# Coarser staging of the S5 side stream, with paired PSUM banks for the S5 outputs and a new pacing rate

A Trainium2 kernel in Tile, reviewed for correctness before it was run.

## The reference

~~~python
import math
import jax, jax.numpy as jnp
from jax import lax
import numpy as np
D_MODEL = 1024
BATCH = 1
SEQ = 1024
DEPTH = 1
DEC_BATCH = 8
DEC_SEQ = 8
PAST_LEN = 8192
PAGE_SIZE = 128
SSD_EXPAND = 2
SSD_WIDTH = SSD_EXPAND * D_MODEL
SSD_HEAD_DIM = 64
SSD_HEADS = SSD_WIDTH // SSD_HEAD_DIM
SSD_GROUPS = 8
SSD_HEADS_PER_GROUP = SSD_HEADS // SSD_GROUPS
SSD_STATE = 128
SSD_CONV = 4
SSD_CHUNK = 128
SSD_CONV_DIM = SSD_WIDTH + 2 * SSD_GROUPS * SSD_STATE
S5_WIDTH = D_MODEL
S5_GROUP_SIZE = 16
S5_GROUPS = S5_WIDTH // S5_GROUP_SIZE
S5_STATE = 64
DT_MIN = 0.001
DT_MAX = 0.1
NORM_EPS = 1e-6
PROJ_SIZES = (SSD_WIDTH, SSD_CONV_DIM, SSD_HEADS, S5_WIDTH, S5_WIDTH, D_MODEL, D_MODEL)
PROJ_DIM = sum(PROJ_SIZES)
kernel_name = 'hybrid_ssd_s5_gated_decode_step'
def rmsnorm(x, w):
    xf = x.astype(jnp.float32)
    xf = xf * lax.rsqrt(jnp.mean(xf * xf, axis=-1, keepdims=True) + NORM_EPS)
    return (xf * w.astype(jnp.float32)).astype(x.dtype)
def causal_conv(xbc, conv_state, w, b):
    full = jnp.concatenate([conv_state.astype(xbc.dtype), xbc], axis=1)
    y = lax.conv_general_dilated(full, w.astype(xbc.dtype)[:, None, :], window_strides=(1,),
                                 padding='VALID', dimension_numbers=('NWC', 'WIO', 'NWC'),
                                 feature_group_count=xbc.shape[-1])
    return y + b.astype(xbc.dtype), full[:, -(SSD_CONV - 1):]
def ssd_chunked(x, dt, A, B, C, init_state):
    b, L = x.shape[0], x.shape[1]
    G, R, P, N = SSD_GROUPS, SSD_HEADS_PER_GROUP, SSD_HEAD_DIM, SSD_STATE
    Q = min(SSD_CHUNK, L)
    nc = -(-L // Q)
    pad = nc * Q - L
    X = x.astype(jnp.float32) * dt[..., None]
    dA = dt * A
    Bf = B.astype(jnp.float32)
    Cf = C.astype(jnp.float32)
    if pad:
        X = jnp.pad(X, ((0, 0), (0, pad), (0, 0), (0, 0)))
        dA = jnp.pad(dA, ((0, 0), (0, pad), (0, 0)))
        Bf = jnp.pad(Bf, ((0, 0), (0, pad), (0, 0), (0, 0)))
        Cf = jnp.pad(Cf, ((0, 0), (0, pad), (0, 0), (0, 0)))
    X = X.reshape(b, nc, Q, G, R, P)
    dA = dA.reshape(b, nc, Q, G, R).transpose(0, 3, 4, 1, 2)
    Bc = Bf.reshape(b, nc, Q, G, N)
    Cc = Cf.reshape(b, nc, Q, G, N)
    A_cs = jnp.cumsum(dA, axis=-1)
    causal = jnp.tril(jnp.ones((Q, Q), dtype=bool))
    Lmat = jnp.exp(jnp.where(causal, A_cs[..., :, None] - A_cs[..., None, :], -jnp.inf))
    CB = jnp.einsum('bclgn,bcsgn->bgcls', Cc, Bc)
    Y_diag = jnp.einsum('bgcls,bgrcls,bcsgrp->bclgrp', CB, Lmat, X)
    decay_states = jnp.exp(A_cs[..., -1:] - A_cs)
    states = jnp.einsum('bclgn,bgrcl,bclgrp->bcgrpn', Bc, decay_states, X)
    s0 = init_state.astype(jnp.float32).reshape(b, 1, G, R, P, N)
    states = jnp.concatenate([s0, states], axis=1)
    cz = jnp.cumsum(jnp.pad(A_cs[..., -1], ((0, 0), (0, 0), (0, 0), (1, 0))), axis=-1)
    causal_c = jnp.tril(jnp.ones((nc + 1, nc + 1), dtype=bool))
    decay_chunk = jnp.exp(jnp.where(causal_c, cz[..., :, None] - cz[..., None, :], -jnp.inf))
    new_states = jnp.einsum('bgrzc,bcgrpn->bzgrpn', decay_chunk, states)
    Y_off = jnp.einsum('bclgn,bcgrpn,bgrcl->bclgrp', Cc, new_states[:, :-1], jnp.exp(A_cs))
    Y = (Y_diag + Y_off).reshape(b, nc * Q, SSD_HEADS, P)[:, :L]
    return Y, new_states[:, -1].reshape(b, SSD_HEADS, P, N)
def s5_scan(u, lam_re, lam_im, log_dt, B_re, B_im, C_re, C_im, D, s0_re, s0_im):
    b, L = u.shape[0], u.shape[1]
    f32 = jnp.float32
    lam = lax.complex(lam_re.astype(f32), lam_im.astype(f32))
    step = jnp.exp(log_dt.astype(f32))[:, None]
    A_bar = jnp.exp(lam * step)
    B_bar = ((A_bar - 1.0) / lam)[..., None] * lax.complex(B_re.astype(f32), B_im.astype(f32))
    uf = u.astype(f32)
    Bu = jnp.einsum('gpk,blgk->blgp', B_bar, uf.reshape(b, L, S5_GROUPS, S5_GROUP_SIZE))
    s0 = lax.complex(s0_re.astype(f32), s0_im.astype(f32))
    Bu = Bu.at[:, 0].add(A_bar * s0)
    A_seq = jnp.broadcast_to(A_bar, Bu.shape)
    def combine(e1, e2):
        a1, b1 = e1
        a2, b2 = e2
        return a2 * a1, a2 * b1 + b2
    _, states = lax.associative_scan(combine, (A_seq, Bu), axis=1)
    Cmat = lax.complex(C_re.astype(f32), C_im.astype(f32))
    y = jnp.einsum('gkp,blgp->blgk', Cmat, states).real.reshape(b, L, S5_WIDTH) + D.astype(f32) * uf
    final = states[:, -1]
    return y.astype(u.dtype), final.real, final.imag
def hybrid_layer(x, conv0, ssm0, re0, im0, norm_w, w_in, conv_w, conv_b, dt_bias, A_log, D_ssd,
                 ssd_norm_w, w_down_ssd, lam_re, lam_im, log_dt, B_re, B_im, C_re, C_im, D_s5,
                 w_glu, b_glu, w_down_s5, w_out):
    b, L = x.shape[0], x.shape[1]
    h = rmsnorm(x, norm_w)
    proj = h @ w_in.astype(h.dtype)
    splits = [int(i) for i in np.cumsum(PROJ_SIZES)[:-1]]
    z_ssd, xbc, dt_raw, u5, z5, g_a, g_b = jnp.split(proj, splits, axis=-1)
    xbc, new_conv = causal_conv(xbc, conv0, conv_w, conv_b)
    xbc = jax.nn.silu(xbc)
    xs, Bs, Cs = jnp.split(xbc, [SSD_WIDTH, SSD_WIDTH + SSD_GROUPS * SSD_STATE], axis=-1)
    xs = xs.reshape(b, L, SSD_HEADS, SSD_HEAD_DIM)
    Bs = Bs.reshape(b, L, SSD_GROUPS, SSD_STATE)
    Cs = Cs.reshape(b, L, SSD_GROUPS, SSD_STATE)
    dt = jax.nn.softplus(dt_raw.astype(jnp.float32) + dt_bias.astype(jnp.float32))
    A = -jnp.exp(A_log.astype(jnp.float32))
    y_ssd, new_ssm = ssd_chunked(xs, dt, A, Bs, Cs, ssm0)
    y_ssd = y_ssd + D_ssd.astype(jnp.float32)[:, None] * xs.astype(jnp.float32)
    yz = (y_ssd.reshape(b, L, SSD_WIDTH) * jax.nn.silu(z_ssd.astype(jnp.float32)))
    yz = yz.reshape(b, L, SSD_GROUPS, SSD_WIDTH // SSD_GROUPS)
    yz = yz * lax.rsqrt(jnp.mean(yz * yz, axis=-1, keepdims=True) + NORM_EPS)
    yz = (yz.reshape(b, L, SSD_WIDTH) * ssd_norm_w.astype(jnp.float32)).astype(x.dtype)
    y_a = yz @ w_down_ssd.astype(x.dtype)
    y5, new_re, new_im = s5_scan(u5, lam_re, lam_im, log_dt, B_re, B_im, C_re, C_im, D_s5, re0, im0)
    y5 = jax.nn.gelu(y5)
    y5 = y5 * jax.nn.sigmoid(y5 @ w_glu.astype(y5.dtype) + b_glu.astype(y5.dtype))
    y5 = y5 * jax.nn.silu(z5)
    y_b = y5 @ w_down_s5.astype(x.dtype)
    mix = jax.nn.sigmoid(g_a) * y_a + jax.nn.sigmoid(g_b) * y_b
    out = x + mix @ w_out.astype(x.dtype)
    return out, new_conv, new_ssm, new_re, new_im
def setup_inputs(seed: int = 0) -> dict:
    key = jax.random.key(seed)
    ks = iter(jax.random.split(key, 40))
    f32 = jnp.float32
    def nrm(shape, scale):
        return jax.random.normal(next(ks), shape, f32) * scale
    def unif(shape, lo, hi):
        return jax.random.uniform(next(ks), shape, f32, lo, hi)
    dt0 = jnp.exp(unif((DEPTH, SSD_HEADS), math.log(DT_MIN), math.log(DT_MAX)))
    return {
        'x_prompt': nrm((BATCH, SEQ, D_MODEL), 1.0),
        'x_sample': nrm((DEC_BATCH, DEC_SEQ, D_MODEL), 1.0),
        'state_conv': nrm((DEPTH, DEC_BATCH, SSD_CONV - 1, SSD_CONV_DIM), 1.0),
        'state_ssm': nrm((DEPTH, DEC_BATCH, SSD_HEADS, SSD_HEAD_DIM, SSD_STATE), 0.5),
        'state_s5_re': nrm((DEPTH, DEC_BATCH, S5_GROUPS, S5_STATE), 0.3),
        'state_s5_im': nrm((DEPTH, DEC_BATCH, S5_GROUPS, S5_STATE), 0.3),
        'norm_w': 1.0 + nrm((DEPTH, D_MODEL), 0.02),
        'w_in': nrm((DEPTH, D_MODEL, PROJ_DIM), D_MODEL ** -0.5),
        'conv_w': nrm((DEPTH, SSD_CONV, SSD_CONV_DIM), SSD_CONV ** -0.5),
        'conv_b': nrm((DEPTH, SSD_CONV_DIM), 0.02),
        'dt_bias': dt0 + jnp.log(-jnp.expm1(-dt0)),
        'A_log': jnp.log(unif((DEPTH, SSD_HEADS), 1.0, 16.0)),
        'D_ssd': 1.0 + nrm((DEPTH, SSD_HEADS), 0.02),
        'ssd_norm_w': 1.0 + nrm((DEPTH, SSD_WIDTH), 0.02),
        'w_down_ssd': nrm((DEPTH, SSD_WIDTH, D_MODEL), SSD_WIDTH ** -0.5),
        'lam_re': -0.5 + nrm((DEPTH, S5_GROUPS, S5_STATE), 0.01),
        'lam_im': math.pi * jnp.arange(S5_STATE, dtype=f32) + nrm((DEPTH, S5_GROUPS, S5_STATE), 0.01),
        'log_dt': unif((DEPTH, S5_GROUPS), math.log(DT_MIN), math.log(DT_MAX)),
        'B_re': nrm((DEPTH, S5_GROUPS, S5_STATE, S5_GROUP_SIZE), (2 * S5_GROUP_SIZE) ** -0.5),
        'B_im': nrm((DEPTH, S5_GROUPS, S5_STATE, S5_GROUP_SIZE), (2 * S5_GROUP_SIZE) ** -0.5),
        'C_re': nrm((DEPTH, S5_GROUPS, S5_GROUP_SIZE, S5_STATE), S5_STATE ** -0.5),
        'C_im': nrm((DEPTH, S5_GROUPS, S5_GROUP_SIZE, S5_STATE), S5_STATE ** -0.5),
        'D_s5': nrm((DEPTH, S5_WIDTH), 1.0),
        'w_glu': nrm((DEPTH, S5_WIDTH, S5_WIDTH), S5_WIDTH ** -0.5),
        'b_glu': nrm((DEPTH, S5_WIDTH), 0.02),
        'w_down_s5': nrm((DEPTH, S5_WIDTH, D_MODEL), S5_WIDTH ** -0.5),
        'w_out': nrm((DEPTH, D_MODEL, D_MODEL), D_MODEL ** -0.5),
        'final_norm_w': 1.0 + nrm((D_MODEL,), 0.02),
    }
def reference(x_prompt, x_sample, state_conv, state_ssm, state_s5_re, state_s5_im, norm_w, w_in,
              conv_w, conv_b, dt_bias, A_log, D_ssd, ssd_norm_w, w_down_ssd, lam_re, lam_im, log_dt,
              B_re, B_im, C_re, C_im, D_s5, w_glu, b_glu, w_down_s5, w_out, final_norm_w):
    def run(x, conv0, ssm0, re0, im0):
        convs, ssms, res, ims = [], [], [], []
        for l in range(DEPTH):
            x, c, s, r, i = hybrid_layer(
                x, conv0[l], ssm0[l], re0[l], im0[l], norm_w[l], w_in[l], conv_w[l], conv_b[l],
                dt_bias[l], A_log[l], D_ssd[l], ssd_norm_w[l], w_down_ssd[l], lam_re[l], lam_im[l],
                log_dt[l], B_re[l], B_im[l], C_re[l], C_im[l], D_s5[l], w_glu[l], b_glu[l],
                w_down_s5[l], w_out[l])
            convs.append(c)
            ssms.append(s)
            res.append(r)
            ims.append(i)
        return (rmsnorm(x, final_norm_w), jnp.stack(convs), jnp.stack(ssms),
                jnp.stack(res), jnp.stack(ims))
    bp = x_prompt.shape[0]
    zc = jnp.zeros((DEPTH, bp, SSD_CONV - 1, SSD_CONV_DIM), x_prompt.dtype)
    zs = jnp.zeros((DEPTH, bp, SSD_HEADS, SSD_HEAD_DIM, SSD_STATE), jnp.float32)
    z5 = jnp.zeros((DEPTH, bp, S5_GROUPS, S5_STATE), jnp.float32)
    y_prompt, conv_p, ssm_p, re_p, im_p = run(x_prompt, zc, zs, z5, z5)
    y_sample, conv_s, ssm_s, re_s, im_s = run(x_sample, state_conv, state_ssm, state_s5_re, state_s5_im)
    return (y_prompt, y_sample, conv_p, ssm_p, re_p, im_p, conv_s, ssm_s, re_s, im_s)
_first_inputs = setup_inputs
def setup_inputs(seed=0):
    import zlib
    import numpy as np
    out = dict(_first_inputs(seed))
    spreads = {}
    factors = {}
    for name, (base, spread) in spreads.items():
        noise = np.random.default_rng([zlib.crc32(name.encode()), seed]).standard_normal(out[name].shape)
        drawn = base * np.exp(spread * noise) if base else spread * noise
        out[name] = __import__('jax').numpy.asarray(drawn.astype(out[name].dtype))
    for name, factor in factors.items():
        out[name] = (out[name] * factor).astype(out[name].dtype)
    return out
_narrow_inputs = setup_inputs
def setup_inputs(seed=0):
    out = dict(_narrow_inputs(seed))
    wider = {'D_ssd': 12.0, 'ssd_norm_w': 6.32, 'lam_re': 4.77, 'b_glu': 12.0, 'final_norm_w': 3.5}
    for name, times in wider.items():
        mean = out[name].mean()
        out[name] = (mean + times * (out[name] - mean)).astype(out[name].dtype)
    return out
_drawn_inputs = setup_inputs
def setup_inputs(seed=0):
    import zlib
    import numpy as np
    out = dict(_drawn_inputs(seed))
    spreads = {}
    factors = {'b_glu': 4.568}
    for name, (base, spread) in spreads.items():
        noise = np.random.default_rng([zlib.crc32(name.encode()), seed]).standard_normal(out[name].shape)
        drawn = base * np.exp(spread * noise) if base else spread * noise
        out[name] = __import__('jax').numpy.asarray(drawn.astype(out[name].dtype))
    for name, factor in factors.items():
        out[name] = (out[name] * factor).astype(out[name].dtype)
    return out
~~~

## The kernel before

This version passed the check below.

Parts that the change does not touch are left out, as marked.

~~~python
import math
from contextlib import ExitStack
from itertools import chain
import numpy as np
import concourse.bacc as bacc
import concourse.bass as bass
import concourse.tile as tile
from concourse import mybir
from concourse.bass_utils import run_bass_kernel_spmd
F32 = mybir.dt.float32
F32R = mybir.dt.float32r
I32 = mybir.dt.int32
AF = mybir.ActivationFunctionType
ALU = mybir.AluOpType
MUL, ADD, SUB, MAX, MIN = ALU.mult, ALU.add, ALU.subtract, ALU.max, ALU.min
P = 128
TOK = 1088
BLOCKS = ((0, 512), (512, 288), (800, 288))
HALF, QTR = 544, 272
RAW, SQ = 4, 7
RATE_S5 = 1.57
BEFORE = (0, 0, 0, 0, 0, 0, 1, 1, 1, 1, 1, 1, 1, 1, 1, 1, 1, 1)
BESIDE = (2, 1, 1, 1, 2, 1, 1, 2, 1, 1, 3, 1, 2, 1, 1, 0, 2, 1)
AFTER = (2, 1, 2, 2, 1, 2, 2, 1, 2, 2, 1, 2, 3, 0, 0)
WARM = 8
EPS = 1e-6
NOSYNC = mybir.DependencyInfo(mybir.DependencyClass.NoSync, mybir.DependencyReason.DATA)
NEG = -1e30
STORES = {2: ((0, 2), (2, 4), (4, 6), (6, 8)), 5: ((0, 1), (5, 6), (1, 3), (6, 7), (3, 5), (7, 8))}
W_GLU, W_DS5, W_DSSD, W_OUT = 80, 88, 96, 112
C_ID, C_TRI, C_NEG, C_STRI, C_SNEG, C_SBLK, C_EYE, C_ONE, C_R4, C_S3, C_S4 = 0, 128, 256, 384, 448, 512, 576, 592, 720, 724, 728
NCONST = 760
K_NW, K_CW, K_CB, K_SNW, K_BG, K_DS, K_D5, K_DTB, K_AL, K_FW = 0, 8, 136, 168, 184, 192, 208, 216, 248, 280
NPACK = 288
class Ordered:
    def __init__(self, tc, engine):
        self.tc, self.engine, self.last, self.filler = tc, engine, None, None
        self.every, self.count = 1, 0
    def __getattr__(self, name):
        f = getattr(self.engine, name)
        def call(*args, **kw):
            ins = f(*args, **kw).ins
            if self.last is not None:
                self.tc.add_manual_dep(ins, self.last.name, NOSYNC, reason="order")
            self.last = ins
            self.count += 1
            if self.filler and self.count % self.every == 0:
                filler, self.filler = self.filler, None
                next(filler, None)
                self.filler = filler
        return call
class Kernel:
    def __init__(self, ctx, tc, a):
        self.ctx, self.tc, self.a, self.nc = ctx, tc, a, tc.nc
        self.n = 0
        self.pe = Ordered(tc, tc.nc.tensor)
        self.sync0 = Ordered(tc, tc.nc.sync)
        self.side = []
        self.credit = 0.0
        self.sums = self.s0 = None
    def pool(self, name, side=None, **kw):
        p = self.tc.tile_pool(name=name, bufs=1, side=side, reuse_waits="tile", **kw)
        return p
    def name(self, s):
        self.n += 1
        return f"{s}_{self.n}"
    def t(self, pool, shape, tag, bufs=1, dt=F32):
        return pool.tile(shape, dt, tag=tag, bufs=bufs, name=self.name(tag))
# ... lines 69 to 72 left out
    def psum(self, tag):
        bufs = {"d": 3, "t": 2, "y": 2, "s": 1}[tag]
        return self.pp.tile([P, 512], F32, tag=tag, bufs=bufs, name=self.name("ps" + tag))
# ... lines 76 to 91 left out
    def rsqrt(self, pool, v, shape, tag, V=None):
        for y in self.rsqrt_steps(pool, v, shape, tag, V or self.nc.vector):
            pass
        return y
    def weights(self, idx, sync=None, S=None, V=None, cut=0):
# ... lines 97 to 106 left out
    def split(w, S, V):
        hi, lo, raw = w
        S.copy(hi, raw)
        V.tensor_tensor(lo, raw, hi.bitcast(F32), op=SUB)
    def dense(self, idx, xh, xl, evac, blocks=BLOCKS, w=None, mid=None):
        wh, wl, _ = w or self.weights(idx)
        n = 8
        for bi, (b0, nb) in enumerate(blocks):
            ps = self.psum("d")
            for k in range(n):
                if mid and k == 4:
                    mid()
                for j, (l, m) in enumerate(((wh, xh), (wl, xh), (wh, xl))):
                    self.mm(ps[:, :nb], l[:, k], m[k][:, b0:b0 + nb],
                            start=k == 0 and j == 0, stop=k == n - 1 and j == 2)
            evac(bi, b0, nb, ps[:, :nb])
            yield nb * len(blocks) / TOK if len(blocks) > 1 else 1
    def drive(self, main, rate=0.0):
        for part in main:
            self.credit += next(rate, 1) if hasattr(rate, "__next__") else rate * (part or 1)
            while self.credit >= 1:
                self.credit -= 1
                self.stage()
    def stage(self):
        while self.side:
            try:
                next(self.side[0])
                return True
            except StopIteration:
                self.side.pop(0)
        return False
    def flush(self):
        while self.stage():
            pass
        self.credit = 0.0
    def cmul_steps(self, E, tmp, shape, ore, oim, ar, ai, br, bi, tag="cm"):
# ... lines 143 to 151 left out
    def cmul(self, *args, **kw):
        for _ in self.cmul_steps(*args, **kw):
            pass
    def setup(self):
        nc, ctx = self.nc, self.ctx
        self.cp = ctx.enter_context(self.pool("const", side="left"))
        self.wp = ctx.enter_context(self.pool("weights", side="left"))
        self.sg = ctx.enter_context(self.pool("stage", side="left"))
        self.pp = ctx.enter_context(self.pool("psum", space=bass.MemoryType.PSUM))
        self.dp = ctx.enter_context(self.tc.tile_pool(name="dram", bufs=1, space=bass.MemoryType.DRAM))
        self.cn = self.t(self.cp, [P, NCONST], "cn")
# ... lines 163 to 169 left out
        for nm, sh in (("cs", [32, TOK]), ("yz", [16, P, TOK]), ("ssq", [8, TOK]), ("rs", [8, TOK]),
                       ("dt", [P, TOK]), ("sz5", [8, P, TOK]), ("ta", [8, P, TOK]), ("tb", [8, P, TOK]), ("mb", [8, P, TOK])):
            self.d[nm] = [self.dp.tile(sh[1:], F32, tag=f"{nm}{i}", name=f"d_{nm}{i}") for i in range(sh[0])] \
                if len(sh) == 3 else self.dp.tile(sh, F32, tag=nm, name=f"d_{nm}")
    def zt(self):
        return self.t(self.sg, [P, 512], "zt", 3)
    def norm_in(self, tiles, dst, V, params):
        nc, a, pk = self.nc, self.a, self.pk
        S, G = Ordered(self.tc, nc.scalar), Ordered(self.tc, nc.gpsimd)
# ... lines 179 to 182 left out
        W = HALF // 4
        nw = lambda k: pk[:, K_NW + k:K_NW + k + 1]
        sl = lambda h: slice(HALF * h, HALF * h + HALF)
        part = lambda h, b: slice(HALF * h + QTR * b, HALF * h + QTR * b + QTR)
        def weight(j, cuts=(0, 8)):
            ws[j] = [self.t(self.wp, [P, 8, P], tag, 2, dt) for tag, dt in (("whi", F32R), ("wlo", F32R), ("raw", F32))]
            for k in zip(cuts, cuts[1:]):
                sync.dma_start(ws[j][2][:, slice(*k)], a["wt"][tiles[j]][:, slice(*k)])
                yield
        def weight_split(j, k0, k1):
            wh, wl, wr = (x[:, k0:k1] for x in ws[j])
            S.copy(wh, wr)
            V.tensor_tensor(wl, wr, wh.bitcast(F32), op=SUB)
        def product(j, h, k):
            wh, wl, _ = ws[j]
            for b in range(2):
                if k == 0:
                    bank[j, h, b] = self.psum("tdyddtyd"[4 * h + 2 * (j % 2) + b])
                for i, (l, m) in enumerate(((wh, self.hh), (wl, self.hh), (wh, self.hl))):
                    self.mm(bank[j, h, b][:, :QTR], l[:, k], m[k][:, part(h, b)], start=k + i == 0, stop=k == 7 and i == 2)
        def pair(j, h, lag):
            for k in range(8 + lag):
# ... lines 205 to 208 left out
                for jj, kk in ((j, k), (j + 1, k - lag)):
                    if kk == 7:
                        for b in range(2):
                            ps = bank[jj, h, b][:, :QTR]
                            if jj < RAW:
                                raw[jj, h, b] = self.t(p0, [P, QTR], "z", 12)
                                if jj < 2:
                                    S.copy(raw[jj, h, b], ps)
                                else:
                                    V.tensor_tensor(raw[jj, h, b], ps, rsb[:, part(h, b)], op=MUL)
# ... lines 219 to 221 left out
        def some(g, n):
            for _ in range(n):
                next(g, None)
        with ExitStack() as st:
            p0 = st.enter_context(self.pool("p0", side="left"))
# ... lines 227 to 229 left out
            S.activation(on, wu[:, :32], AF.Copy, bias=1.0)
            acc = [self.psum("s"), None]
            for _ in range(WARM):
                self.mm(acc[0][:, :P], wu, wu, start=True, stop=True)
            xr, sq, half = {}, {}, {}
            rsb = self.t(p0, [P, TOK], "rsb")
            def load(h, k):
# ... lines 237 to 245 left out
            def add(h, ks):
                acc[h] = acc[h] or self.psum("s")
                for k in ks:
                    for j in range(4):
                        self.mm(acc[h][32 * j:32 * j + 32, :W], on, sq[h, k][:, W * j:W * j + W], start=k == 0, stop=k == 7)
            def norms(h):
                v = self.t(p0, [P, W], "v")
                V.tensor_scalar(v, acc[h][:, :W], 1.0 / 1024, EPS, op0=MUL, op1=ADD)
                rs = self.rsqrt(p0, v, [P, W], "r", V)
                half[h] = self.t(p0, [P, 4, W], "sq", SQ)
                V.tensor_tensor(half[h], rs.unsqueeze(1).to_broadcast([P, 4, W]),
                                self.cn[:, C_R4:C_R4 + 4].unsqueeze(2).to_broadcast([P, 4, W]), op=MUL)
            def spread(h, b):
                ps = self.psum("s")
                self.mm(ps[:, :QTR], self.ones, half[h][:, 2 * b:2 * b + 2].rearrange("p j w -> p (j w)"), start=True, stop=True)
                S.copy(rsb[:, part(h, b)], ps[:, :QTR])
            def steps(h, b, tag):
                ps = self.psum(tag)[:, :QTR]
                for k in range(8):
                    j = k % 4
# ... lines 266 to 298 left out
            load(0, 0)
            next(w0)
            load(0, 1)
            next(w0)
            for k in range(2, 8):
                if k == 3:
# ... lines 305 to 318 left out
            for k in range(2, 8):
                if k == 4:
                    S.copy(ws[1][0], ws[1][2])
                split_hi(k, 0)
                split_lo(k, 0)
# ... lines 324 to 333 left out
            A = pair(0, 0, 4)
# ... lines 335 to 341 left out
            some(weight(3), 1)
            next(params)
            gt = gates(0, (0, 1))
            A = pair(0, 1, 4)
# ... lines 346 to 369 left out
            A = pair(2, 0, 4)
# ... lines 371 to 382 left out
            A = pair(2, 1, 4)
# ... lines 384 to 405 left out
    def decays(self, p):
        nc, pk, cn = self.nc, self.pk, self.cn
        V, S = nc.vector, nc.scalar
        W = 288
# ... lines 410 to 488 left out
    def conv_tile(self, p, idx, mt, out):
        nc = self.nc
        V, S, G = nc.vector, nc.scalar, nc.gpsimd
# ... lines 492 to 495 left out
        def evac(bi, b0, nb, ps):
            if bi < 2:
                S.copy(xp[:, 3 + b0:3 + b0 + nb], ps)
            else:
# ... lines 500 to 505 left out
                W = 1112
# ... lines 507 to 538 left out
    def ssd(self, p, g, xcs, szs):
        nc, a = self.nc, self.a
        V, S, G = nc.vector, nc.scalar, nc.gpsimd
# ... lines 542 to 551 left out
        def prepare(c):
            smp = c == 8
            L = 64 if smp else P
# ... lines 555 to 602 left out
        def earlier():
            C = chunk[8][3][3]
            ps = self.psum("s")
            for b in range(8):
                self.mm(ps[32 * (b % 4):32 * (b % 4) + 32, 256 * (b // 4):256 * (b // 4) + 256],
                        C[:, 32 * (b // 4):32 * (b // 4) + 32], s0[:, b], start=True, stop=True)
            past = self.t(p, [P, 2, 4, 64], "bca", 2)
            V.tensor_tensor(past, ps.rearrange("p (b h q) -> p b h q", b=2, h=4),
# ... lines 611 to 614 left out
            return past
        def outputs(c, past=None):
            L, hc, cl, xs, ea, m, bt, xdt, xd, bx = chunk[c]
            smp = c == 8
            for q in range(2):
                yp = self.psum("y")
                two = [(2 * q + hh, yp[64 * hh:64 * hh + 64, :L]) for hh in range(2)]
                hs = lambda h: slice(64 * h, 64 * h + 64)
                for h, o in two:
                    self.mm(o, xdt[:L, hs(h)], m[:L, h], start=True, stop=c == 0)
                if smp:
                    for b in range(2):
                        for h, o in two:
                            self.mm(o[:, 32 * b:32 * b + 32], past[:, b, h],
                                    self.cn[:, :160].rearrange("p (j c) -> p j c", c=40)[:, :, :8], start=False, stop=b == 1)
                elif c > 0:
                    for h, o in two:
                        self.mm(o, state[0][:, hs(h)], ea[:, h], start=False, stop=True)
                V.scalar_tensor_tensor(ys[q][:, cl], xs[q], self.pk[:, K_DS + 2 * g + q:K_DS + 2 * g + q + 1], yp[:, :L], op0=MUL, op1=ADD)
            if not smp:
                sp = self.psum("s")
                self.mm(sp[:, :256], bt, xd, start=True, stop=True)
                new = self.t(p, [P, 256], "st", 2)
                if c == 0:
# ... lines 639 to 646 left out
        def round_(r):
            bx, x3 = chunk[8][-1][r]
            for tag, b in ((("s", 0), ("t", 2)), (("y", 0), ("y", 2)))[r]:
                sp = self.psum(tag)
                for j in range(2):
                    self.mm(sp[:, 256 * j:256 * j + 256], bx[:, b + j], x3, start=True, stop=True)
                sv = s0[:, 4 * r + b:4 * r + b + 2].rearrange("p b q -> p (b q)")
                V.tensor_tensor(sv, sv, sp, op=ADD)
# ... lines 655 to 658 left out
        if self.sums:
            self.sums()
            yield
        outputs(8, past)
        yield
        for r in range(2):
# ... lines 665 to 670 left out
        for c in range(8):
            if c < 7:
                prepare(c + 1)
                yield
            outputs(c)
            yield
        for q in range(2):
# ... lines 678 to 683 left out
        def sums():
            ps = self.psum("s")
            for j in range(4):
                for q in range(n):
                    self.mm(ps[32 * j:32 * j + 32, :272], self.ones[:, :32], xcs[q][:, 272 * j:272 * j + 272], start=q == 0, stop=q == n - 1)
            r = self.zt()[:, :272]
            S.copy(r, ps[:, :272])
            for j in range(4):
                nc.sync.dma_start(self.d["ssq"][g:g + 1, 272 * j:272 * j + 272], r[32 * j:32 * j + 1])
        self.sums = sums
    def s5_params(self, p, px, V):
        nc, a = self.nc, self.a
        G = nc.gpsimd
# ... lines 697 to 703 left out
        self.sync0.dma_start(self.st0, a["s5s"])
        tm = lambda nm, w=64: self.t(px, [P, w], nm)
        yield
        def exp(x, w, nm, want_m1):
# ... lines 708 to 741 left out
        yield
        step, _ = yield from exp(x, 32, "ex1", False)
        ar = tm("ar")
        V.tensor_tensor(ar[:, :32], lr, step, op=MUL)
# ... lines 746 to 750 left out
        yield
        mag, magm1 = yield from exp(ar, 64, "ex2", True)
        two_pi = 2 * np.pi
        c1 = 6.28125
        c2 = float(np.float32(np.floor((two_pi - c1) * 2 ** 22) / 2 ** 22))
        c3 = float(np.float32(two_pi - c1 - c2))
        def reduce(x):
# ... lines 758 to 762 left out
            for c in (c1, c2, c3):
                V.scalar_tensor_tensor(x, n, -c, x, op0=MUL, op1=ADD)
                yield
        yield from reduce(ang[:, :32])
        V.tensor_scalar(ang[:, 32:], ang[:, :32], 8.0, None, op0=MUL)
        yield
        yield from reduce(ang[:, 32:])
        h, h2, sn, cs = tm("h"), tm("h2"), tm("sn"), tm("cs")
        V.tensor_scalar(h, ang, 0.5, None, op0=MUL)
# ... lines 772 to 819 left out
        cf = tm("cf")
        yield from self.cmul_steps(V, px, [P, 32], cf[:, :32], cf[:, 32:], m_re, a_im[:, :32], il[:, :32], il[:, 32:])
        b3 = lambda x, n=16: x.unsqueeze(2).to_broadcast([P, 32, n])
        self.bb = self.t(p, [P, 2, 32, 16], "bb")
        yield from self.cmul_steps(V, px, [P, 32, 16], self.bb[:, 0], self.bb[:, 1], b3(cf[:, :32]), b3(cf[:, 32:]), bp[:, 0], bp[:, 1])
        ap = self.ap = self.t(p, [P, 2, 32, 9], "ap")
        V.memset(ap[:, 0, :, 0], 1.0)
# ... lines 827 to 834 left out
        for lo, n in ((1, 1), (2, 2), (4, 3)):
            yield from self.cmul_steps(V, px, [P, 32, n], ap[:, 0, :, lo + 1:lo + 1 + n], ap[:, 1, :, lo + 1:lo + 1 + n],
                      ap[:, 0, :, 1:1 + n], ap[:, 1, :, 1:1 + n], b3(ap[:, 0, :, lo], n), b3(ap[:, 1, :, lo], n))
        self.apr = self.t(p, [P, 2, 32, 8], "apr")
# ... lines 839 to 850 left out
        for n in (1, 2, 4, 8):
            yield from self.cmul_steps(V, px, [P, 32, n], e1[:, 0, :, n:2 * n], e1[:, 1, :, n:2 * n], e1[:, 0, :, :n], e1[:, 1, :, :n],
                      b3(e1[:, 0, :, n - 1], n), b3(e1[:, 1, :, n - 1], n))
        V.memset(e16[:, 0, :, 0], 1.0)
# ... lines 855 to 859 left out
        for lo, hi, n, o in ((1, 1, 1, 2), (1, 2, 1, 3), (2, 2, 1, 4), (1, 4, 3, 5)):
            yield from self.cmul_steps(V, px, [P, 32, n], e16[:, 0, :, o:o + n], e16[:, 1, :, o:o + n], e16[:, 0, :, lo:lo + n], e16[:, 1, :, lo:lo + n],
                      b3(e16[:, 0, :, hi], n), b3(e16[:, 1, :, hi], n))
        self.fin = self.t(p, [P, 2, 32, 9], "fin")
    def u_tile(self, p, i):
        nc = self.nc
        S = nc.scalar
        ub = self.t(p, [P, 8, 136], "ub", 1)
        def evac(bi, b0, nb, ps):
            npr = min(nb, 1024 - b0)
            S.copy(ub[:, :, 8 + b0 // 8:8 + (b0 + npr) // 8], ps[:, :npr].rearrange("p (c j) -> p j c", j=8))
            if npr < nb:
                S.copy(ub[:, :, 0:8], ps[:, npr:].rearrange("p (c j) -> p j c", j=8))
                nc.sync.dma_start(self.ud[i].rearrange("(j k) g c -> (k g) j c", j=8), ub)
        yield from self.dense(48 + i, self.hh, self.hl, evac)
    def s5(self, p):
        nc, a = self.nc, self.a
        V, S, G = nc.vector, nc.scalar, nc.gpsimd
        B = [dict() for _ in range(9)]
        def kernels(i):
# ... lines 880 to 882 left out
            gd = self.dp.tile([P, 240], F32, tag=f"gd{i}", name=f"d_gd{i}")
            C4 = lambda x: x.unsqueeze(2).to_broadcast([P, 4, 9, 16])
            A4 = lambda x, n: x.unsqueeze(3).to_broadcast([P, 4, n, 16])
            cc = self.cp5[:, :, ps4]
            CA = self.t(p, [P, 2, 4, 9, 16], "CA", 3)
            f = lambda x: x.rearrange("p q t k -> p (q t k)")
            t1, t2 = self.t(p, [P, 4, 9, 16], "ca1"), self.t(p, [P, 4, 9, 16], "ca2")
            V.tensor_tensor(t1, C4(cc[:, 0]), A4(ap[:, 0], 9), op=MUL)
# ... lines 891 to 895 left out
            V.scalar_tensor_tensor(f(CA[:, 1]), f(t1), -1.0, f(t2), op0=MUL, op1=SUB)
            b["CA"] = CAf = CA.rearrange("p r q t k -> p r q (t k)")
            bd = self.t(p, [P, 2, 4, 32], "bd")
            G.memset(bd, 0.0)
            G.tensor_copy(bd[:64, :, :, 0:16], bb[:64])
            G.tensor_copy(bd[64:, :, :, 16:32], bb[64:])
            Bs = b["Bs"] = self.t(p, [P, 2, 4, 8, 16], "Bs")
            B4 = lambda x: x.unsqueeze(2).to_broadcast([P, 4, 8, 16])
            self.cmul(V, p, [P, 4, 8, 16], Bs[:, 0], Bs[:, 1], A4(apr[:, 0], 8), A4(apr[:, 1], 8), B4(bb[:, 0]), B4(bb[:, 1]))
            yield
            kp = self.psum("t")
            for q in range(4):
                for r in range(2):
                    self.mm(kp[32 * q:32 * q + 32, :P], bd[:, r, q], CAf[:, r, q, :P], start=r == 0, stop=r == 1)
            gb = self.t(p, [P, 240], "gb")
            G.memset(gb[:, :112], 0.0)
            V.scalar_tensor_tensor(gb[:, 112:128], self.cn[:, C_EYE:C_EYE + 16], self.pk[:, K_D5 + i:K_D5 + i + 1], kp[:, :16], op0=MUL, op1=ADD)
            V.tensor_copy(gb[:, 128:], kp[:, 16:P])
            nc.sync.dma_start(gd, gb)
            bT = b["bT"] = self.t(p, [P, 2, 4, P], "bT")
            for r in range(2):
                ps = self.psum(("t", "s")[r])
                for q in range(4):
                    self.tr(ps[:, q * P:(q + 1) * P], Bs[:, r, q].rearrange("p j k -> p (j k)"), self.ident)
                S.copy(bT[:, r].rearrange("p q m -> p (q m)"), ps)
            yield
            Tp = b["Tp"] = self.t(p, [P, 8, P], "Tp", 2)
            for j in range(8):
                nc.sync.dma_start(Tp[16 * j:16 * j + 16], gd.rearrange("(g k) c -> k g c", g=8)[:, :, 112 - 16 * j:240 - 16 * j])
        def inputs(i):
            b = B[i]
            ps4 = slice(4 * i, 4 * i + 4)
            U = b["U"] = self.t(p, [P, 8, 136], "U", 2)
            nc.sync.dma_start(U, self.ud[i])
            tb = self.t(p, [P, 2, 4, 8, 16], "tb")
            X4 = lambda x: x.unsqueeze(3).to_broadcast([P, 4, 8, 16])
            Y4 = lambda x: x.unsqueeze(2).to_broadcast([P, 4, 8, 16])
            self.cmul(V, p, [P, 4, 8, 16], tb[:, 0], tb[:, 1], X4(self.e16[:, 0, ps4]), X4(self.e16[:, 1, ps4]),
                      Y4(self.e1[:, 0, ps4]), Y4(self.e1[:, 1, ps4]))
            tv = tb.rearrange("p r q a b -> p r q (a b)")
            yield
            bs = self.t(p, [P, 2, 4, 136], "bs")
            for q2 in range(2):
                for r in range(2):
                    ps = self.psum("yt"[q2])
                    for qq in range(2):
                        q = 2 * q2 + qq
                        for e in range(2):
                            self.mm(ps[64 * e:64 * e + 64, 136 * qq:136 * qq + 136], b["bT"][:, r, q, 64 * e:64 * e + 64],
                                    U[:, 2 * q + e], start=True, stop=True)
                    S.copy(bs[:, r, 2 * q2:2 * q2 + 2].rearrange("p q c -> p (q c)"), ps[:, :272])
                yield
            br = self.t(p, [P, 2, 4, P], "br")
            bpr = bs[:, :, :, 8:]
            for o, x, y, op in ((0, 0, 1, ADD), (1, 1, 0, SUB)):
                t1, t2 = self.t(p, [P, 4, P], "ca1"), self.t(p, [P, 4, P], "ca2")
                V.tensor_tensor(t1, bpr[:, x], tv[:, 0], op=MUL)
                V.tensor_tensor(t2, bpr[:, y], tv[:, 1], op=MUL)
                V.tensor_tensor(br[:, o], t1, t2, op=op)
            sc = self.t(p, [P, 2, 4, P], "sc")
            for q in range(4):
                r8 = self.r8[:, 4 * i + q:4 * i + q + 1].to_broadcast([P, P])
                for r in range(2):
                    V.tensor_tensor_scan(sc[:, r, q], r8, br[:, r, q], 0.0, op0=MUL, op1=ADD)
            Sb = b["Sb"] = self.t(p, [P, 2, 4, 137], "Sb", 2)
            for r in range(2):
                G.tensor_copy(Sb[:, r, :, 0:8], self.st0[:, r, ps4])
                G.memset(Sb[:, r, :, 8:9], 0.0)
            so = Sb[:, :, :, 9:]
            self.cmul(V, p, [P, 4, P], so[:, 0], so[:, 1], sc[:, 0], sc[:, 1], tv[:, 0], tv[:, 1], tag="ca")
            G.tensor_copy(self.fin[:, :, ps4, 8], Sb[:, :, :, 136])
            a8 = lambda r: self.ap[:, r, ps4, 8].unsqueeze(2).to_broadcast([P, 4, 8])
            s0 = self.st0[:, :, ps4]
            fs = self.t(p, [P, 2, 4, 8], "fs")
            self.cmul(G, p, [P, 4, 8], fs[:, 0], fs[:, 1], a8(0), a8(1), s0[:, 0], s0[:, 1], tag="cf")
            for r in range(2):
                G.tensor_tensor(self.fin[:, r, ps4, 0:8], fs[:, r], bs[:, r, :, 0:8], op=ADD)
        def outputs(i):
            b = B[i]
            yb = self.t(p, [P, 8, 136], "yb")
            CAf, Tp, U, Sb = b["CA"], b["Tp"], b["U"], b["Sb"]
            for q in range(4):
                ps = [self.psum("yt"[q % 2]) for _ in range(2)]
                for e in range(2):
                    self.mm(ps[e][:, :136], Tp[:, 2 * q + e], U[:, 2 * q + e], start=True, stop=False)
                for r in range(2):
                    for e in range(2):
                        rs = slice(64 * e, 64 * e + 64)
                        self.mm(ps[e][:, :136], CAf[rs, r, q, 16:], Sb[rs, r, q, :136], start=False, stop=r == 1)
                for e in range(2):
                    S.copy(yb[:, 2 * q + e], ps[e][:, :136])
                yield
            nc.sync.dma_start(self.yd[i], yb)
        def run(g, n=99):
            for _, _ in zip(range(n), g):
                yield
        ker = [kernels(i) for i in range(8)]
        next(ker[0])
        yield
        yield from run(ker[0])
        for i in range(9):
            if i < 8:
                inp = inputs(i)
                next(inp)
                if i < 7:
                    next(ker[i + 1])
                yield
                yield from run(inp, 2)
                for _ in inp:
                    pass
                yield
            if i:
                yield from outputs(i - 1)
            if i < 7:
                yield from run(ker[i + 1])
        nc.sync.dma_start(a["s5o"], self.fin)
    def gelu_tile(self, p, i):
        nc = self.nc
        V, S = nc.vector, nc.scalar
        yl = self.t(p, [P, 8, 136], "yl", 2)
        nc.sync.dma_start(yl, self.yd[i].rearrange("(i k) g c -> (k g) i c", i=8))
        yg = self.t(p, [P, TOK], "yg", 2)
        S.activation(yg[:, :1024].rearrange("p (c j) -> p j c", j=8), yl[:, :, 8:], AF.Gelu_apprx_tanh)
        S.activation(yg[:, 1024:].rearrange("p (c j) -> p j c", j=8), yl[:, :, :8], AF.Gelu_apprx_tanh)
        S.copy(self.yh[i], yg)
        V.tensor_tensor(self.yl[i], yg, self.yh[i].bitcast(F32), op=SUB)
    def glu(self, p, gh, gl):
        nc, pk = self.nc, self.pk
        V, S, G = nc.vector, nc.scalar, nc.gpsimd
        bh = self.t(p, [P, 8], "bh")
        V.tensor_scalar(bh, pk[:, K_BG:K_BG + 8], 0.5, None, op0=MUL)
        for m in range(8):
            sz = self.t(p, [P, TOK], "sz", 2)
            nc.sync.dma_start(sz, self.d["sz5"][m])
            y = self.t(p, [P, TOK], "y", 1)
            G.tensor_tensor(y, self.yh[m].bitcast(F32), self.yl[m].bitcast(F32), op=ADD)
            G.tensor_tensor(sz, sz, y, op=MUL)
            def evac(bi, b0, nb, ps):
                sl = slice(b0, b0 + nb)
                t = self.zt()[:, :nb]
                S.activation(t, ps, AF.Tanh, scale=0.5, bias=bh[:, m:m + 1])
                V.scalar_tensor_tensor(t, t, 1.0, sz[:, sl], op0=ADD, op1=MUL)
                S.activation(gh[m][:, sl], t, AF.Copy, scale=0.25)
                V.scalar_tensor_tensor(gl[m][:, sl], t, 0.25, gh[m][:, sl].bitcast(F32), op0=MUL, op1=SUB)
            yield from self.dense(W_GLU + m, self.yh, self.yl, evac)
    def down_s5(self, gh, gl):
        nc = self.nc
        for m in range(8):
            def evac(bi, b0, nb, ps):
                sl = slice(b0, b0 + nb)
                tb = self.zt()[:, :nb]
                nc.sync.dma_start(tb, self.d["tb"][m][:, sl])
                nc.vector.scalar_tensor_tensor(tb, tb, 1.0, ps, op0=ADD, op1=MUL)
                nc.sync.dma_start(self.d["mb"][m][:, sl], tb)
            yield from self.dense(W_DS5 + m, gh, gl, evac)
    def group_norms(self, p):
        nc = self.nc
        V = nc.vector
        v = self.t(p, [P, 68], "gv")
        flat = lambda d: d.rearrange("g t -> (g t)").rearrange("(p c) -> p c", c=68)
        nc.sync.dma_start(v, flat(self.d["ssq"]))
        V.tensor_scalar(v, v, 1.0 / 256, EPS, op0=MUL, op1=ADD)
        r = self.rsqrt(p, v, [P, 68], "gn")
        nc.sync.dma_start(flat(self.d["rs"]), r)
    def yn_block(self, p, t0, hs, ls):
        nc = self.nc
        V, S = nc.vector, nc.scalar
        for k in range(16):
            if k % 2 == 0:
                rb = self.t(p, [P, HALF], "rb", 2)
                nc.sync.dma_start(rb, self.d["rs"][k // 2:k // 2 + 1, t0:t0 + HALF].partition_broadcast(P).rearrange("p o t -> p (o t)"))
            yz = self.t(p, [P, HALF], "yz", 3)
            nc.sync.dma_start(yz, self.d["yz"][k][:, t0:t0 + HALF])
            V.scalar_tensor_tensor(yz, yz, self.pk[:, K_SNW + k:K_SNW + k + 1], rb, op0=MUL, op1=MUL)
            h, l = self.t(p, [P, HALF], "ynh", 16, F32R), self.t(p, [P, HALF], "ynl", 16, F32R)
            S.copy(h, yz)
            V.tensor_tensor(l, yz, h.bitcast(F32), op=SUB)
            hs.append(h)
            ls.append(l)
            yield
    def down_ssd(self, p, t0, yn, mh, ml):
        nc = self.nc
        V, S = nc.vector, nc.scalar
        for m in range(8):
            ta, mb = self.t(p, [P, HALF], "ta", 2), self.t(p, [P, HALF], "mb", 2)
            nc.sync.dma_start(ta, self.d["ta"][m][:, t0:t0 + HALF])
            nc.sync.dma_start(mb, self.d["mb"][m][:, t0:t0 + HALF])
            ps = [self.psum("d") for _ in range(2)]
            for half in range(2):
                wh, wl, _ = self.weights(W_DSSD + 2 * m + half)
                for q in range(2):
                    qs = slice(QTR * q, QTR * q + QTR)
                    for k in range(8):
                        yh, yl = (c[8 * half + k][:, qs] for c in yn)
                        for j, (l, r) in enumerate(((wh, yh), (wl, yh), (wh, yl))):
                            self.mm(ps[q][:, :QTR], l[:, k], r, start=half + k + j == 0, stop=half == 1 and k == 7 and j == 2)
                    if half == 1:
                        V.scalar_tensor_tensor(ta[:, qs], ta[:, qs], 1.0, ps[q][:, :QTR], op0=ADD, op1=MUL)
                        V.tensor_tensor(ta[:, qs], ta[:, qs], mb[:, qs], op=ADD)
# ... lines 1095 to 1097 left out
    def out_proj(self, p, t0, mh, ml, last):
        nc, a = self.nc, self.a
        V, S, G = nc.vector, nc.scalar, nc.gpsimd
# ... lines 1101 to 1105 left out
        W = QTR // 4
        todo = []
        sync = Ordered(self.tc, nc.sync)
        if last:
            V, S = Ordered(self.tc, V), Ordered(self.tc, S)
        def add(q, sqs):
            acc[q] = self.psum("y")
            for sq in sqs:
                for j in range(4):
                    self.mm(acc[q][32 * j:32 * j + 32, :W], self.ones[:, :32], sq[:, W * j:W * j + W],
                            start=sq is sqs[0], stop=sq is sqs[-1])
        def norm(q):
            v = self.t(p, [P, W], "fv", 2)
            V.tensor_scalar(v, acc[q][:, :W], 1.0 / 1024, EPS, op0=MUL, op1=ADD)
            for rs in self.rsqrt_steps(p, v, [P, W], "fr", V):
                yield
            ex[q] = self.t(p, [P, 4, W], "fx", 2)
            V.tensor_tensor(ex[q], rs.unsqueeze(1).to_broadcast([P, 4, W]),
                            self.cn[:, C_R4:C_R4 + 4].unsqueeze(2).to_broadcast([P, 4, W]), op=MUL)
        def spread(q):
            rp[q] = self.psum("t")
            self.mm(rp[q][:, :QTR], self.ones, ex[q].rearrange("p j w -> p (j w)"), start=True, stop=True)
        def result(q, n):
            rc = self.zt()
            if n > 2:
                S.copy(rc[:, :QTR], rp[q][:, :QTR])
            for i in range(n):
                o = xo[q][:, i]
                V.scalar_tensor_tensor(o, o, self.pk[:, K_FW + i:K_FW + i + 1], rp[q][:, :QTR], op0=MUL, op1=MUL)
            if n == 2:
                S.copy(rc[:, :QTR], rp[q][:, :QTR])
            for i in range(n, 8):
                o = xo[q][:, i]
# ... lines 1139 to 1146 left out
        for m, q in order:
            if m not in ws:
                ws[m] = self.weights(W_OUT + m)
            def evac(_, b0, nb, ps):
                o = xo[q][:, m]
                V.tensor_tensor(o, o, ps, op=ADD)
                for _ in chain(*first):
                    pass
                sq = total[q] if m == 0 else self.zt()
                S.activation(sq[:, :nb], o, AF.Square)
# ... lines 1157 to 1162 left out
            def mid():
                add(*todo.pop())
                first.append(norm(0))
                for _ in zip(range(5), first[0]):
                    pass
            yield from self.dense(None, mh, ml, evac, blocks=((QTR * q, QTR),), w=ws[m], mid=mid if last and (m, q) == (6, 1) else None)
        def end():
            if last:
# ... lines 1171 to 1173 left out
            for q in (1,) if last else (0, 1):
                for _ in norm(q):
                    pass
                yield
                spread(q)
                result(q, 5)
        self.ending = end()
    def build(self):
# ... lines 1182 to 1185 left out
        self.ud = [self.dp.tile([P, 8, 136], F32, tag=f"ud{i}", name=f"d_ud{i}") for i in range(8)]
        self.yd = [self.dp.tile([P, 8, 136], F32, tag=f"yd{i}", name=f"d_yd{i}") for i in range(8)]
        p = left.enter_context(self.pool("s5", side="left"))
        V = Ordered(self.tc, nc.vector)
        with ExitStack() as sx:
            params = self.s5_params(p, sx.enter_context(self.pool("s5x", side="left")), V)
            start = self.norm_in([56 + m for m in range(6)], self.d["sz5"], V, params)
            next(start)
            self.side = [params]
            self.drive(start, 1)
# ... lines 1196 to 1199 left out
        for i in range(8):
            if i == 0:
                self.side = [self.s5(py)]
            self.drive(self.u_tile(py, i), RATE_S5 if i else 0.67)
            if i == 0:
                self.credit = -1.0
        for m in range(8):
            self.drive(self.tanh_out(64 + m, self.d["ta"][m]), RATE_S5)
        self.flush()
        left.close()
        p = left.enter_context(self.pool("ssd", side="left"))
        self.cso = self.t(p, [P, 32, 9, 3], "cso")
        dec = self.decays(p)
        next(dec)
        nc.sync.dma_start(self.cso, a["cst"])
        self.cwh = self.pk[:, K_CW:K_CW + 160]
        nc.vector.tensor_scalar(self.cwh, self.cwh, 0.5, None, op0=MUL)
        dec = self.decays(p)
        next(dec)
        self.side = [dec]
        for g in range(8):
# ... lines 1221 to 1292 left out
_PERM = (np.arange(8)[:, None, None] * 128 + np.arange(8)[None, None, :] * 16 + np.arange(16)[None, :, None]).reshape(-1)
def _tiles(w):
    K, M = w.shape
# ... lines 1296 to 1299 left out
def host_in(x_prompt, x_sample, state_conv, state_ssm, state_s5_re, state_s5_im, norm_w, w_in,
# ... lines 1301 to 1314 left out
    wdt = np.ascontiguousarray(w[:, 6144:6176].reshape(8, P, 32).transpose(1, 0, 2))
    col = lambda v: np.asarray(v).reshape(-1, P).T
    pk = np.zeros((P, NPACK), np.float32)
    pk[:, K_NW:K_NW + 8] = col(f(norm_w)[0])
# ... lines 1319 to 1326 left out
    pk[:, K_AL:K_AL + 32] = f(A_log)[0][None]
    grp = lambda v: _pairs(f(v)[0])
    s5p = np.stack([grp(lam_re), grp(lam_im), _pairs(np.repeat(f(log_dt)[0][:, None], 64, axis=1))], axis=1)
    s5b = np.stack([grp(B_re), grp(B_im)], axis=1)
# ... lines 1331 to 1339 left out
_OUTS = {"y": (P, 8, TOK), "conv": (P, 32, 9, 3), "ssm_p": (8, P, 256), "ssm_s": (8, P, 8, 256), "s5o": (P, 2, 32, 9)}
# ... lines 1341 to 1352 left out
def kernel(**inputs):
    arrays = {k: np.ascontiguousarray(v) for k, v in host_in(**inputs).items()}
    nc = bacc.Bacc("TRN2", target_bir_lowering=False, num_devices=1)
    a = {k: nc.dram_tensor(k, v.shape, mybir.dt.from_np(v.dtype), kind="ExternalInput").ap() for k, v in arrays.items()}
    for k, s in _OUTS.items():
        a[k] = nc.dram_tensor(k, s, F32, kind="ExternalOutput").ap()
# ... lines 1359 to 1363 left out
~~~

## The change

The S5 scan runs as a side generator threaded between the projection matmuls of `u_tile` and `tanh_out`. The change cuts it into fewer, larger stages: `outputs` becomes one plain call, `inputs` loses its inner yields and `run` goes away. In `outputs`, two head-pairs share each PSUM bank, so all eight Toeplitz products issue first, the state products follow, and four wide ScalarE copies replace eight narrow ones. `RATE_S5` drops to 0.72 so that the smaller number of stages still spreads over the same main matmuls.

~~~diff
--- before.py
+++ after.py
@@ -17,9 +17,9 @@
 TOK = 1088
 BLOCKS = ((0, 512), (512, 288), (800, 288))
 HALF, QTR = 544, 272
 RAW, SQ = 4, 7
-RATE_S5 = 1.57
+RATE_S5 = 0.72
 BEFORE = (0, 0, 0, 0, 0, 0, 1, 1, 1, 1, 1, 1, 1, 1, 1, 1, 1, 1)
 BESIDE = (2, 1, 1, 1, 2, 1, 1, 2, 1, 1, 3, 1, 2, 1, 1, 0, 2, 1)
 AFTER = (2, 1, 2, 2, 1, 2, 2, 1, 2, 2, 1, 2, 3, 0, 0)
 WARM = 8
@@ -943,9 +943,8 @@
                         for e in range(2):
                             self.mm(ps[64 * e:64 * e + 64, 136 * qq:136 * qq + 136], b["bT"][:, r, q, 64 * e:64 * e + 64],
                                     U[:, 2 * q + e], start=True, stop=True)
                     S.copy(bs[:, r, 2 * q2:2 * q2 + 2].rearrange("p q c -> p (q c)"), ps[:, :272])
-                yield
             br = self.t(p, [P, 2, 4, P], "br")
             bpr = bs[:, :, :, 8:]
             for o, x, y, op in ((0, 0, 1, ADD), (1, 1, 0, SUB)):
                 t1, t2 = self.t(p, [P, 4, P], "ca1"), self.t(p, [P, 4, P], "ca2")
@@ -973,42 +972,42 @@
         def outputs(i):
             b = B[i]
             yb = self.t(p, [P, 8, 136], "yb")
             CAf, Tp, U, Sb = b["CA"], b["Tp"], b["U"], b["Sb"]
+            ps = [self.psum("yt"[n // 2]) for n in range(4)]
+            half = lambda q, e: ps[2 * (q // 2) + e][:, 136 * (q % 2):136 * (q % 2) + 136]
             for q in range(4):
-                ps = [self.psum("yt"[q % 2]) for _ in range(2)]
                 for e in range(2):
-                    self.mm(ps[e][:, :136], Tp[:, 2 * q + e], U[:, 2 * q + e], start=True, stop=False)
+                    self.mm(half(q, e), Tp[:, 2 * q + e], U[:, 2 * q + e], start=q % 2 == 0, stop=False)
+            for q in range(4):
                 for r in range(2):
                     for e in range(2):
                         rs = slice(64 * e, 64 * e + 64)
-                        self.mm(ps[e][:, :136], CAf[rs, r, q, 16:], Sb[rs, r, q, :136], start=False, stop=r == 1)
-                for e in range(2):
-                    S.copy(yb[:, 2 * q + e], ps[e][:, :136])
-                yield
+                        self.mm(half(q, e), CAf[rs, r, q, 16:], Sb[rs, r, q, :136], start=False, stop=r == 1 and q % 2 == 1)
+                if q % 2:
+                    for e in range(2):
+                        S.copy(yb[:, 2 * q - 2 + e:2 * q + 1 + e:2], ps[q - 1 + e][:, :272].rearrange("p (q c) -> p q c", q=2))
             nc.sync.dma_start(self.yd[i], yb)
-        def run(g, n=99):
-            for _, _ in zip(range(n), g):
-                yield
         ker = [kernels(i) for i in range(8)]
-        next(ker[0])
-        yield
-        yield from run(ker[0])
+        for _ in range(2):
+            next(ker[0])
+            yield
         for i in range(9):
             if i < 8:
+                next(ker[i], None)
                 inp = inputs(i)
                 next(inp)
                 if i < 7:
                     next(ker[i + 1])
                 yield
-                yield from run(inp, 2)
-                for _ in inp:
-                    pass
+                next(inp, None)
                 yield
             if i:
-                yield from outputs(i - 1)
+                outputs(i - 1)
+                yield
             if i < 7:
-                yield from run(ker[i + 1])
+                next(ker[i + 1])
+                yield
         nc.sync.dma_start(a["s5o"], self.fin)
     def gelu_tile(self, p, i):
         nc = self.nc
         V, S = nc.vector, nc.scalar
~~~

## The check

The check is the build for the chip, then a run in the instruction-level simulator with its race detector on. The run must end, and the outputs must be finite and agree with the reference within bounds. The ways it can end:

A. it passes
B. a data race: two accesses to the same memory (SBUF, PSUM or DRAM) that nothing orders, a PSUM bank conflict among them
C. a semaphore race: a wait that different increments can meet, or an increment or clear that is not ordered with a wait and can change what the wait sees
D. deadlock or hang: instructions wait on each other for ever, whether the build finds the cycle, the simulator stops, or the run times out
E. NaN or inf turns up in an output or on the way
F. wrong values: finite, but they differ from the reference by more than the check allows
G. a read of memory that was never written or still holds another tile's data, or an access out of bounds
H. the build refuses the kernel: no space, an operand or instruction that the hardware rules do not allow, or a check of the builder such as low-precision accumulation
I. the chip stops the program with an error

## The review, before the run

**Shared PSUM banks in `outputs` (least trusted).** `ps` takes two "y" and two "t" tiles, and `half(q, e)` maps q=0,1 to `ps[e]` and q=2,3 to `ps[2+e]`, at columns 0:136 and 136:272. That is 1088 bytes of a 2 KiB bank.

Only even q carries `start=True`. By the Trainium skill's PSUM page, that clears the written-bits of the whole bank over the quadrants written, here all four since M=128. The first write of odd q has `start=False`, finds its bits clear and overwrites whatever the previous tile left. No second start falls in the bank, so q=0's partial sum keeps its bits while q=1 opens.

The state products then add on both halves. This needs q=0's start to execute before q=1's first write. `self.pe = Ordered(...)` chains PE instructions, assuming the omitted `mm` uses it, and PE runs in order.

The only `stop` is the last matmul of each bank (`r == 1 and q % 2 == 1`), just before that bank is read. The unchanged `ssd` outputs already end a group on a column subset, with `stop=b == 1` on `o[:, 32 * b:32 * b + 32]`. The residual risk is a tool that treats the non-start first write as a read of old bytes.

**Row tiles.** The K=64 products at partitions 0 and 64 alternate with e, and e also selects the bank. Two row tiles therefore never target one bank, as before.

**Evacuation.** For q=1 the destination `yb[:, 0+e:3+e:2]` is groups e and e+2, read from `ps[e]`. For q=3 it is 4+e and 6+e, read from `ps[2+e]`. The old index was 2q+e, so they match. Both sides are [P, 2, 136]. ScalarE reads `ps[0]` and `ps[1]` while PE writes `ps[2]` and `ps[3]`, which are other banks.

**PSUM slots.** "y" and "t" have two slots each, and `outputs` now holds all four. Earlier holders are the `inputs` banks, evacuated into `bs`, `kp`, the first `bT` bank and, for the last call, the banks of the previous `outputs`. All their reads precede `outputs` in program order. No other y or t tile is created until the four copies have been emitted. The main stream's `dense` uses "d". No slot cycle.

**Generator counts.** In the visible code `kernels` yields twice: segment 1 (CA, Bs), segment 2 (kp, bT), then Tp at exhaustion.
- ker[0] gets two `next` calls, then `next(ker[0], None)`.
- ker[i+1] gets two `next` calls in trip i, and its Tp at the top of trip i+1.
- ker[7] is completed at i=7.
- `inputs` now has one yield, so `next(inp)` and `next(inp, None)` finish it.
- `outputs` contains no yield, so the plain call executes it.

**SBUF reuse.** The program order of the segments inside the side stream is unchanged. CA (3 slots) holds i-1, i and i+1. U, Tp and Sb (2 slots) reuse the slot of i-2, last read by `outputs(i-2)` one trip earlier. bT (1 slot) for i+1 is written after `inputs(i)` read its predecessor.

**Pacing against `ud`.** `inputs(i)` must be emitted after `u_tile(i)` writes `ud[i]`. A tile yields 1.412, 0.794 and 0.794. Taking credit as zero beforehand:
- Tile 0 at 0.67 gives 2.01 credits, so stages 1 and 2 are ker[0] only. Credit is then set to -1.
- At 0.72 the steps are 1.016, 0.572 and 0.572. Stage 3 (reads `ud[0]`) falls at the end of tile 1.
- Stage 6 (`ud[1]`) falls in tile 3, stage 10 (`ud[2]`) in tile 5, and stage 14 (`ud[3]`) in tile 7.
- Later reads come after every `u_tile`.

There are 33 yields in all. About 16 run beside `u_tile` and 17 beside `tanh_out`. `flush()` runs the rest, including the `s5o` store, before `left.close()`.

**Numerics.** Each half still sums Tp·U, then r=0, then r=1. The operands and their order are unchanged. No new tile shape or dtype appears, so space is unaffected.

Chances: A 90%, B 1%, C 1%, D 2%, E 1%, F 2%, G 1%, H 2%, I 0%.

Forecast: A.

## The result

The version passed the check. It also gave the right result on a Trainium2 chip.

## An earlier try

An earlier version of this change failed with a data race:

~~~text
PsumBankConflict: PSUM bank conflict (core 0): PE WRITE(psy_399_2447) and the earlier PE WRITE(psy_399_2447) both use PSUM bank 6, partitions 0-31, and nothing orders them: the earlier instruction is PE instruction #1213 and engine PE is only synchronized with PE instructions through #1180. PSUM collision: two Tensor Engine matmuls from different row tiles (stationary operands at SBUF partitions 0 and 64, tiling mode 64x128) write the same PSUM bank quadrant (partitions 0-127 and 0-127) without ordering. The PE array runs different row tiles of one tiling mode concurrently; on trn2 this is NRT error 1004 (PSUM_COLLISION) at 4 or more fp32 columns per matmul and silently wrong sums at 1-2 columns. Order the two with a semaphore wait, or put them on different banks. (neuron-cc's scheduler fences such pairs, in a pass concourse does not run; Tile serializes the accesses to each PSUM bank.)
Prior Instruction I-2459 :  PE Matmult out=[dt.float32@psy_399_2447_set:[[512, 128], [1, 136]]] in=[dt.float32@Sb_330_2093_set:[[1096, 64], [1, 136]], dt.float32@CA_272_1798_set+16:[[1152, 64], [1, 128]]] start_tensor_calc=False stop_tensor_calc=False tile_size=(64, 128) tile_position=(0, 0) 
[cut]
~~~

From that version to this one:

~~~diff
--- before.py
+++ after.py
@@ -967,28 +967,31 @@
             s0 = self.st0[:, :, ps4]
             fs = self.t(p, [P, 2, 4, 8], "fs")
             self.cmul(G, p, [P, 4, 8], fs[:, 0], fs[:, 1], a8(0), a8(1), s0[:, 0], s0[:, 1], tag="cf")
             for r in range(2):
                 G.tensor_tensor(self.fin[:, r, ps4, 0:8], fs[:, r], bs[:, r, :, 0:8], op=ADD)
         def outputs(i):
             b = B[i]
             yb = self.t(p, [P, 8, 136], "yb")
             CAf, Tp, U, Sb = b["CA"], b["Tp"], b["U"], b["Sb"]
-            ps = [self.psum("yt"[q // 2]) for q in range(4)]
+            ps = [self.psum("yt"[n // 2]) for n in range(4)]
+            half = lambda q, e: ps[2 * (q // 2) + e][:, 136 * (q % 2):136 * (q % 2) + 136]
             for q in range(4):
                 for e in range(2):
-                    self.mm(ps[q][:, 136 * e:136 * e + 136], Tp[:, 2 * q + e], U[:, 2 * q + e], start=e == 0, stop=False)
+                    self.mm(half(q, e), Tp[:, 2 * q + e], U[:, 2 * q + e], start=q % 2 == 0, stop=False)
             for q in range(4):
                 for r in range(2):
                     for e in range(2):
                         rs = slice(64 * e, 64 * e + 64)
-                        self.mm(ps[q][:, 136 * e:136 * e + 136], CAf[rs, r, q, 16:], Sb[rs, r, q, :136], start=False, stop=r == 1)
-                S.copy(yb[:, 2 * q:2 * q + 2].rearrange("p e c -> p (e c)"), ps[q][:, :272])
+                        self.mm(half(q, e), CAf[rs, r, q, 16:], Sb[rs, r, q, :136], start=False, stop=r == 1 and q % 2 == 1)
+                if q % 2:
+                    for e in range(2):
+                        S.copy(yb[:, 2 * q - 2 + e:2 * q + 1 + e:2], ps[q - 1 + e][:, :272].rearrange("p (q c) -> p q c", q=2))
             nc.sync.dma_start(self.yd[i], yb)
         ker = [kernels(i) for i in range(8)]
         for _ in range(2):
             next(ker[0])
             yield
         for i in range(9):
             if i < 8:
                 next(ker[i], None)
                 inp = inputs(i)
~~~

## Which parts matter

Each of these was run through the same check:

- the change without its part at lines 21 to 21 (from `RATE_S5 = 1.57`) of the kernel before: produced NaN or inf ("NonfiniteError: d_ud4_130 has 139264 nan elements, 100%")
- the change without its part at lines 984 to 998 (from `self.mm(ps[e][:, :136], CAf[rs, r, q, 16:], Sb[rs, r, q, :136], start=`) of the kernel before: produced NaN or inf ("NonfiniteError: d_yd0_134 has 139264 nan elements, 100%")

## Why

Row tiles, pacing and the plain call each have a run above that shows what happens when they are got wrong. The start flags and the slots have none.

**Row tiles and banks.** The state products use `rs = slice(64 * e, 64 * e + 64)`, so e=0 and e=1 are different row tiles of the PE array. In the earlier try, q chose the bank and e chose the column half: `ps[q][:, 136 * e:136 * e + 136]`. The two row tiles then wrote the same bank one after the other.

The checker named such a pair and said the PE was "only synchronized with PE instructions through #1180". The printed prior instruction has tile position (0, 0), no offset into `Sb` and `+16` into `CA`. By the shapes of those tiles that is q=0, r=0, e=0. Disjoint columns did not help, nor did the issue order of the PE stream.

The passing version swaps the two indices: `half = lambda q, e: ps[2 * (q // 2) + e][:, 136 * (q % 2):136 * (q % 2) + 136]`. Now e chooses the bank, so a bank receives state products from one row tile only. The Toeplitz products contract over all 128 rows and leave no second row tile of that mode in the bank. The copies follow the layout: `ps[q - 1 + e]` holds groups 2q-2+e and 2q+e, which is what the step-2 slice of `yb` names.

**Start flags.** `start=q % 2 == 0` starts each bank once. The Trainium skill's PSUM page says a start clears the written-bits of the whole bank over the quadrants written. A second start for odd q would therefore make q=0's first state product overwrite its Toeplitz part. On the chip that would be finite and wrong (not run). As written, odd q finds clear bits and overwrites, and everything after it adds.

**Pacing.** Nothing but emission order puts `u_tile(i)`'s store to `ud[i]` before the load in `inputs(i)`. The new stages that load `ud[0]`, `ud[1]`, … are stages 3, 6, 10, 14, 18, and so on.

With 1.57 kept, tile 1 starts at credit -1.0 and each tile adds 2.216, 1.247 and 1.247.
- Tile 1 runs stages 3 to 5, tile 2 runs 6 to 10, and tile 3 runs 11 to 15, leaving 0.13.
- Tile 4's first block runs stages 16 and 17, and its second block runs stage 18.
- Stage 18 loads `ud[4]`, but the store is issued only in the third block's evacuation.

The run without that part reported exactly `d_ud4_130`, every element NaN. At 0.72 the steps are 1.016, 0.572 and 0.572. Stage 14 then falls after tile 7's first block, and stage 18 comes after all the `u_tile` calls.

**Generator or plain call.** The new driver calls `outputs(i - 1)` as a statement, which works only because `outputs` no longer contains `yield`. Line 987 of the version before is that `yield`. With lines 984 to 998 left as they were, it remains, so the call builds a generator that nobody advances and `yd` is never stored. `d_yd0_134` came out wholly NaN.

**Slots.** `outputs` takes both "y" and both "t" banks. The earlier users, in `inputs` (for the last call, those of the previous `outputs`), are copied out before it in program order, and `kp` of the next kernel comes after the copies.

**Not settled.** The lines-984-to-998 run stops before it says anything about flags or banks. No run varies the start flags or the single `stop` alone. The body of `mm` and `tanh_out` are not shown.

## On a chip

This version also gave the right result on a Trainium2 chip, so for the inputs run there the pass was borne out. The chip itself would not report a wrong start flag: the Trainium skill's PSUM page says a start that clears another group's bits gives wrong numbers and no error, and that bits and data persist from earlier kernels. Nothing shown gives the speed of the new pacing.

## The review in hindsight

The forecast was right, and two steps decided it. "Two row tiles therefore never target one bank, as before" closes the very fault the earlier try had. It follows from reading `rs` together with the bank index in `half`.

The stage-by-stage credit count closes the other. It puts `ud[3]` in tile 7 and later loads after every `u_tile`. The same arithmetic at 1.57 lands on `ud[4]`, as the run reported. That also supports its count of two stages in tile 0, though not a starting credit of exactly zero.

The line "`outputs` contains no yield, so the plain call executes it" covers the third place where a run failed.

The runs do not bear out the ranking of risks, though none of them varies the start flags alone. The written-bits sharing was called least trusted, while the faults seen in runs were row-tile placement, pacing and the undriven generator. Row tiles got two sentences, and the review did not say that PE issue order alone would not have been enough there. The figure of 17 stages beside `tanh_out` rests on lines not shown.

## What to carry to other kernels

When matmul outputs are packed into shared PSUM banks, find which index selects the operand partitions and which selects the bank. Matmuls from different row tiles of one tiling mode must not share a bank quadrant unordered, even at disjoint columns in one PE stream. When a side generator is cut into fewer stages, recount at which main step each stage falls, because a rate that suited the old stages can run a load ahead of its store. When a generator becomes a plain call, check that no `yield` is left in its body, or the work is silently skipped.
